# A change to a kernel

A Trainium2 kernel in raw Bass. Each change is traced through the code before it is run; then its result is given, and at the end why.

## The inputs

From the reference program:

~~~python
D_MODEL = 1024
BATCH = 1
SEQ = 256
DEPTH = 1
EPS = 1e-6
CHUNK = 128
SSD_INNER = D_MODEL
SSD_HEADDIM = 64
SSD_HEADS = SSD_INNER // SSD_HEADDIM
SSD_GROUPS = 2
SSD_STATE = 128
SSD_CONV = 4
SSD_CONV_DIM = SSD_INNER + 2 * SSD_GROUPS * SSD_STATE
LRU_WIDTH = D_MODEL
LRU_BLOCKS = 4
LRU_BLOCK = LRU_WIDTH // LRU_BLOCKS
LRU_CONV = 4
LRU_C = 8.0
RET_HEADS = 4
RET_QK_DIM = D_MODEL // (2 * RET_HEADS)
RET_V_DIM = D_MODEL // RET_HEADS
RET_WIDTH = RET_HEADS * RET_V_DIM
ROPE_BASE = 10000.0
FFN_DIM = 3 * D_MODEL
FFN_CONV = 3
N_BRANCHES = 3
IN_SPLITS = (SSD_INNER, SSD_CONV_DIM, SSD_HEADS, LRU_WIDTH, LRU_WIDTH,
             RET_HEADS * RET_QK_DIM, RET_HEADS * RET_QK_DIM, RET_WIDTH, RET_WIDTH,
             N_BRANCHES * D_MODEL)
IN_PROJ_DIM = sum(IN_SPLITS)
DEPTH_2 = 2
CTX_LEN = 256
GRID_W = 64
CONV_W = D_MODEL // 4
CONV_K = 31
MLSTM_DH = 64
MLSTM_W = D_MODEL // 4
MLSTM_HEADS = MLSTM_W // MLSTM_DH
MLSTM_CHUNK = 64
DIFF_DH = 64
Q_BLOCK = 128
def setup_inputs(seed=0):
    out = dict(first_inputs(seed))
    for name, value in second_inputs(seed + 1).items():
        if name != "x":
            out[name + "_2"] = value
    return out
def setup_inputs(seed=0):
    import zlib
    import numpy as np
    out = dict(_drawn_inputs(seed))
    spreads = {}
    factors = {'ssd_conv_b': 3.247,
     'ssd_norm': 4.365,
     'lru_b_a': 8.0,
     'lru_b_i': 8.0,
     'norm_ffn': 3.254,
     'ffn_conv_b': 4.229,
     'norm1_g_2': 5.349,
     'norm2_g_2': 4.538,
     'conv_b_2': 7.593,
     'conv_ln_g_2': 8.0,
     'conv_ln_b_2': 8.0,
     'mlstm_norm_g_2': 8.0,
     'diff_norm_g_2': 7.104,
     'final_g_2': 2.966}
    for name, (base, spread) in spreads.items():
        noise = np.random.default_rng([zlib.crc32(name.encode()), seed]).standard_normal(out[name].shape)
        drawn = base * np.exp(spread * noise) if base else spread * noise
        out[name] = jnp.asarray(drawn.astype(out[name].dtype))
    for name, factor in factors.items():
        out[name] = (out[name] * factor).astype(out[name].dtype)
    return out
~~~

## The kernel

This version passes the check below. Parts that the changes do not touch are left out, as marked.

~~~python
import math
from contextlib import ExitStack
import numpy as np
import concourse.bass as bass
from concourse import mybir
F32 = mybir.dt.float32
F32R = mybir.dt.float32r
U32 = mybir.dt.uint32
ALU = mybir.AluOpType
ACT = mybir.ActivationFunctionType
AX = mybir.AxisListType
P = 128
# ... lines 13 to 15 left out
TT = T // P
EPS = 1e-6
NS = 6
NH = 4
SLOT = D
# ... lines 21 to 24 left out
ML_H, ML_D = 4, 64
DF_H = 4
CONV_K = 31
PEER_H, TOPK, NK = 8, 16, 128
# ... lines 29 to 71 left out
    put(c, CONST, "iota", np.tile(i.astype(f), (P, 1)))
# ... lines 73 to 82 left out
        for row in (r, 64 + r):
# ... lines 84 to 87 left out
    put(c, CONST, "gather", np.tile(np.eye(32, 24, dtype=f), (4, 1)))
# ... lines 89 to 133 left out
    def link(ins):
        n[0] += 1
        ins.then_inc(sem, 1)
        eng.wait_ge(sem, n[0])
    return link
def build(nc, x, smalls, consts, mix_tables, tables, axial, w_in1, w_lru, w_br, w_o1, w_f1, w_f2, ada, w_in2,
          w_out2, w_q2, keys2, peer_u, peer_v, u_rows, v_rows, lam, out):
    ctx = ExitStack()
    with ctx:
# ... lines 143 to 148 left out
        SM = sb("SM", [P, N_SMALL])
        ones = sb("ones", [P, P])
        eps = sb("eps", [P, 8])
        MODS = sb("MODS", [P, LAYERS, 48, 2])
# ... lines 153 to 155 left out
        G, ring_hi = pair_of("ring_hi", [P, NH, SLOT])
# ... lines 157 to 160 left out
        arena = sb("arena", [P, n_arena])
        bank = [ctx.enter_context(nc.psum_tensor(f"bank{i}", [P, 512], F32)) for i in range(8)]
        w_ready = [ctx.enter_context(nc.semaphore(f"w_ready{i}")) for i in range(NS)]
        blocks_done = ctx.enter_context(nc.semaphore("blocks_done"))
        def cc(name):
            o, n = CONST[name]
            return CS[:, o:o + n]
# ... lines 168 to 314 left out
        rows_ = A.take(512)
# ... lines 316 to 346 left out
        Q0, V0, Z0, G0 = 21, 29, 37, 45
# ... lines 348 to 360 left out
        with Phase("x_hi", "x_lo", "first_lo", "squares", "sums", "a_root", "by_act", "by_dve", "scaled", "a_chain", "v_chain",
# ... lines 362 to 607 left out
            def _(dve):
# ... lines 609 to 623 left out
                def scale(b, rows=P):
# ... lines 625 to 627 left out
                def taps(b):
                    _, dst, i = kinds[b]
                    w, bias, nb = (("ssd_conv_w", "ssd_conv_b", 12) if dst is xbc else ("lru_conv_w", "lru_conv_b", 8))
# ... lines 631 to 634 left out
                    for j in range(1, 4):
                        tap = sm(w)[:, (3 - j) * nb + i:(3 - j) * nb + i + 1]
                        ins = dve.scalar_tensor_tensor(y[:, j:], ps[:, 0:T - j], tap, y[:, j:], ALU.mult, ALU.add)
# ... lines 638 to 813 left out
            def _(act):
# ... lines 815 to 835 left out
                def extras(b):
# ... lines 837 to 876 left out
                    if LRU0 <= b < LRU0 + 8:
# ... lines 878 to 882 left out
                        act.activation(r_g[:, o, :], bank[5 + o % 2][:, 0:T], ACT.Sigmoid,
                                       bias=sm("lru_b_a")[:, o:o + 1]).then_inc(a_gates, 1)
                        act.activation(i_g[:, o, :], bank[5 + o % 2][:, T:2 * T], ACT.Sigmoid,
                                       bias=sm("lru_b_i")[:, o:o + 1]).then_inc(a_gates, 1)
# ... lines 887 to 1079 left out
        with Phase("v_conv", "a_gelu", "by_dve", "v_chain", "a_hi", "p_lo", "sums", "a_root", "ctx_in", "f_high", "f_low") as (
# ... lines 1081 to 1116 left out
            def _(dve):
                link = linker(dve, v_chain)
                def scale(b):
# ... lines 1120 to 1152 left out
        with Phase("lam_in", "by_dve", "v_chain", "v_lam", "a_lam", "v_scale", "a_scale", "c_sq", "c_sum", "c_root", "c_normed",
# ... lines 1154 to 1194 left out
            def _(act):
# ... lines 1196 to 1206 left out
                for d in range(KT):
# ... lines 1208 to 1210 left out
                    act.activation(lat_sq[:, d, :], xl(d), ACT.Square, scale=fold_scale[:, d:d + 1]).then_inc(l_sq, 1)
                    act.activation(fin_sq[:, d, :], xl(d), ACT.Square, scale=D ** -0.5).then_inc(f_sq, 1)
                    if d == 2:
                        act.wait_ge(c_sum, 1)
                        act.activation(ctx_rs, bank[5][:, 0:T], ACT.Sqrt, bias=eps[:, 0:1]).then_inc(c_root, 1)
                    if 3 <= d < 5:
                        for kt in range(4 * d - 12, 4 * d - 8):
                            act.wait_ge(c_normed, kt + 1)
                            act.activation(XH[:, 0, kt, :], H[:, kt, 0, :], ACT.Identity,
                                           bias=MODS[:, 0, kt, 0:1]).then_inc(c_high, 1)
# ... lines 1221 to 1265 left out
        for l in range(LAYERS):
# ... lines 1267 to 1290 left out
            rows = 36
# ... lines 1292 to 1352 left out
            slots = 2 * nb + 4
# ... lines 1354 to 1378 left out
            with Phase("by_act", "by_dve", "padded", "tables_in", "v_tap", "a_hi", "a_soft", "v_state", "a_en",
# ... lines 1380 to 1406 left out
                def _(pe):
# ... lines 1408 to 1429 left out
                    def step(b, s, kt):
# ... lines 1431 to 1588 left out
                def _(act):
                    link = linker(act, a_chain)
                    def keep_values(s):
                        name, i = turn_at[s]
                        act.wait_ge(vt_ps, turned_by(s))
                        if name == "mv":
                            act.wait_ge(padded, 3)
                            act.activation(v_aug[:, :, 2 * i:2 * i + 2, 0:ML_D],
                                           bank[7][:, :].rearrange("p (t h e) -> p t h e", t=4, h=2), ACT.Copy).then_inc(a_vt, 1)
                        else:
                            act.activation(dv_tok[:, :, i * P:(i + 1) * P],
                                           bank[7][:, :].rearrange("p (t c) -> p t c", t=4), ACT.Copy).then_inc(a_vt, 1)
                    def evacuate(b):
# ... lines 1602 to 1611 left out
                        act.activation(dst, bank[bank_of(b)][:, a:], ACT.Sigmoid if name == "sig" else ACT.Copy,
                                       scale=ML_D ** -0.5 if name == "mk" else 1.0).then_inc(by_act, 1)
# ... lines 1614 to 1626 left out
                    def softmax(n):
# ... lines 1628 to 1630 left out
                        for s in range(2):
                            act.wait_ge(v_max, 2 * n + s + 1)
                            act.activation(E[:, n % 2, s, 0:nk], bank[5 + s][:, 0:nk], ACT.Exp,
                                           bias=stats[:, n % 2, s:s + 1], scale=0.125,
                                           accum_out=stats[:, n % 2, 2 + s:3 + s]).then_inc(a_exp, 1)
                    def keep_weights(n):
# ... lines 1637 to 1640 left out
                        act.activation(pT[:, n % 2, 0:nk], bank[7][:, 0:nk], ACT.Copy).then_inc(a_pt, 1)
# ... lines 1642 to 1648 left out
                    def between(s):
                        if s == conv_at[0] + 1:
                            for i in range(2):
                                act.wait_ge(v_cent, i + 1)
                                act.activation(csq[:, i, t0:], acc[:, i, t0:], ACT.Square, scale=T ** -0.5).then_inc(a_csq, 1)
                        if s == root_at:
                            act.wait_ge(var_ps, 1)
                            act.activation(crs[:, t0:], bank[conv_bank][:, t0:], ACT.Sqrt, bias=eps[:, 0:1]).then_inc(a_root, 1)
# ... lines 1657 to 1675 left out
                    act.activation(NR[:, 0:T], bank[4][:, 0:T], ACT.Sqrt, bias=lat_eps).then_inc(n_root, 1)
                    if not last:
                        act.activation(NR[:, T:], bank[6][:, 0:T], ACT.Sqrt, bias=eps[:, 0:1])
                    for kt in range(KT):
                        act.wait_ge(n_normed, kt + 1)
                        act.activation(XH[:, 1, kt, :], hl(kt), ACT.Identity, bias=mod[:, kt, 1:2]).then_inc(n_high, 1)
                    for b in range(nb):
# ... lines 1683 to 1688 left out
                        if b == 0:
# ... lines 1690 to 1692 left out
                            act.activation(Lt, Lt, ACT.Ln, bias=1.0).then_inc(a_soft, 1)
                        if b == 5:
# ... lines 1695 to 1697 left out
                            act.activation(stack_r[0:rows, :], Mx, ACT.Copy).then_inc(a_stack, 1)
                            act.activation(selm_r.rearrange("p a b c -> p (a b c)")[0:100],
                                           pT.rearrange("p a b -> p (a b)")[0:100], ACT.Copy).then_inc(a_stack, 1)
                            act.activation(En, En, ACT.Exp, scale=-1.0).then_inc(a_en, 1)
# ... lines 1702 to 1715 left out
                def _(dve):
# ... lines 1717 to 1766 left out
                    def tap(j):
                        k, i = divmod(j, 2)
# ... lines 1769 to 1776 left out
                    def keep_tokens():
                        dve.wait_ge(tok_ps, 1)
                        dve.tensor_copy(u_tok.rearrange("p a b -> p (a b)"), bank[4][:, 0:4 * rows])
                        link(dve.tensor_copy(en_tok.rearrange("p a b -> p (a b)"), bank[4][:, 4 * rows:8 * rows]))
                        dve.wait_ge(a_stack, 1)
                        dve.tensor_tensor(stack_r[64:100, :], Mx, stack_r[0:rows, :].bitcast(F32), ALU.subtract).then_inc(v_stack, 1)
                        dve.memset(rec, 0.0).then_inc(v_tok, 1)
                    def rope(h):
                        dve.wait_ge(tables_in, 32)
                        dve.wait_ge(rot_in, 64 * (h + 1))
                        for e, x in enumerate(qk(h)):
# ... lines 1788 to 1819 left out
                    def finish(h, d):
# ... lines 1821 to 1827 left out
                        rb = rec[:, d, a:4].unsqueeze(2).to_broadcast([P, tall, ML_D])
# ... lines 1829 to 1837 left out
                    def head(h, k):
# ... lines 1839 to 1842 left out
                        elif k < 2:
# ... lines 1844 to 1887 left out
                    def scale_heads():
# ... lines 1889 to 1891 left out
                        dve.tensor_tensor(hv, hv, ms[:, 4 * a:16].unsqueeze(2).to_broadcast([P, 4 * tall, ML_D]),
# ... lines 1893 to 1921 left out
                    for s in range(2 * NH, slots):
# ... lines 1923 to 1941 left out
                    for tt in range(a, 4):
                        y = yd[:, tt, :].rearrange("p (h e) -> p h e", h=DF_H)
                        dve.tensor_tensor(y, y, dmean[:, 4 * tt:4 * tt + 4].unsqueeze(2).to_broadcast([P, DF_H, P]),
# ... lines 1945 to 1957 left out
            if not last:
                A.at = 0
                R = A.take(2, T)
                S = A.take(NK, T)
                hotA = A.take(2, 4, P)
                hotB = A.take(2, 4, P)
                idx_u = A.take(T).bitcast(U32)
                share = A.take(T)
                act_ = A.take(PEER_H * TOPK)
                neg = A.take(T)
                late = A.take(4, T)
# ... lines 1969 to 1983 left out
                zsum = work.take(2, PEER_H)
                half = work.take(2, PEER_H, TOPK)
                cand2 = S2.rearrange("p i k -> p (i k)").rearrange("p (h k) -> p h k", k=256)
                rows_, cols_ = (R[:, i, :] for i in range(2))
                rs = NR[:, 0:T]
# ... lines 1989 to 1995 stand in the diff
                    return [q for q in range(QUADS) if first_row[q] == c]
                def built(c):
# ... lines 1998 to 2011 stand in the diff
                        stream(sp, 16 + 2 * NK)
                        sp.wait_ge(keys_in, 16)
# ... lines 2014 to 2031 stand in the diff
                            s, b = divmod(i, 8)
                            if i >= 4:
                                pe.wait_ge(by_q, i - 3)
                            product(pe, n0 + i, bank[4 + i % 4][:, 0:T], lambda kt: H[:, kt, s, :])
                        def scores(n):
# ... lines 2037 to 2065 left out
                        def build(q):
                            pe.wait_ge(v_hot, q + 1)
# ... lines 2068 to 2070 left out
                            for u in range(4):
                                mm = pe.matmul(bank[q % 4][:, u * P:(u + 1) * P], hotA[:, q % 2, u, :], hotB[:, q % 2, u, :],
                                               start=True, stop=True)
                            mm.then_inc(g_ps, 1)
# ... lines 2075 to 2096 left out
                        for c in range(NK):
                            for q in quads_at(c):
# ... lines 2099 to 2107 left out
                        pe.wait_ge(a_rest, QUADS)
                        pe.wait_ge(v_late, NK - G0)
# ... lines 2110 to 2112 left out
                    def _(act):
                        def keep_query(i):
                            act.wait_ge(blocks_done, n0 + i + 1)
                            act.activation(qT[:, i % 8, :], bank[4 + i % 4][:, 0:T], ACT.Copy).then_inc(by_q, 1)
                        def keep_tokens(n, i):
                            act.activation(H[:, 4 * n + 2 * i:4 * n + 2 * i + 2, 0, :],
                                           bank[2 * n + i][:, :].rearrange("p (a t) -> p a t", a=2), ACT.Copy).then_inc(a_xt, 1)
                        def keep_scores(n):
                            if n >= TT:
                                act.wait_ge(v_idx, n - TT + 1)
                            for b in range(4):
                                act.wait_ge(s_ps, 2 * n + b % 2 + 1)
                                act.activation(SC[n % TT][:, 8 * (b % 2) + b // 2:8 * (b % 2) + 8:2, :],
                                               bank[b][:, :].rearrange("p (h n) -> p h n", h=4), ACT.Copy).then_inc(a_s, 1)
                        def softmax(n):
                            act.wait_ge(v_diff, n + 1)
                            act.activation(top[n % TT], top[n % TT], ACT.Exp).then_inc(a_e, 1)
# ... lines 2130 to 2147 stand in the diff
                        def gelu(c):
                            act.wait_ge(blocks_done, n0 + u0 + c + 1)
                            act.activation(S[:, c, :], bank[4 + c % 4][:, 0:T], ACT.Gelu).then_inc(a_gelu, 1)
                        def gelu_late(c):
                            t = 4 * built(c)
                            act.wait_ge(blocks_done, n0 + u0 + c + 1)
                            if c >= G0 + 4:
                                act.wait_ge(v_late, c - G0 - 3)
                            g = act.activation(late[:, c % 4, 0:t], bank[4 + c % 4][:, 0:t], ACT.Gelu)
                            if t < T:
                                g = act.activation(S[:, c, t:], bank[4 + c % 4][:, t:T], ACT.Gelu)
                            g.then_inc(a_gelu, 1)
                        def keep_rest(q):
                            act.wait_ge(v_g, q + 1)
                            f = first_row[q]
                            act.activation(S[:, f:, 4 * q:4 * q + 4],
# ... lines 2164 to 2171 stand in the diff
                                           bias=mod[:, 24 + kt, 1:2]).then_inc(n_high, 1)
                            keep_query(kt)
                        act.wait_ge(xt_ps, 1)
                        for n in range(TT):
                            for i in range(2):
# ... lines 2177 to 2190 left out
                                keep_scores(3)
                            if c == 66:
                                softmax(2)
                        softmax(3)
                        keep_found(0)
# ... lines 2196 to 2212 stand in the diff
                        step = [0]
# ... lines 2214 to 2238 stand in the diff
                                credit[0] -= 1.45
                                if step[0] < until:
                                    spend()
                        def top16(n, src, scratch, val, idx, us, fill):
                            for i in range(n):
# ... lines 2244 to 2259 left out
                        def shares(n):
                            t = top[n % TT]
                            dst = share[:, n * PICKS:(n + 1) * PICKS] if n < TT else found[n - TT][:, 2, :]
# ... lines 2263 to 2265 left out
                            w = dve.tensor_tensor(dst.rearrange("p (h k) -> p h k", k=TOPK), t,
                                                  zsum[:, 0, :].unsqueeze(2).to_broadcast([P, PEER_H, TOPK]), ALU.mult)
# ... lines 2268 to 2271 left out
                        def search(n):
# ... lines 2273 to 2287 left out
                            link(dve.tensor_tensor(c4, bh[:, :, 0, :].unsqueeze(3).to_broadcast(wide),
                                                   bh[:, :, 1, :].unsqueeze(2).to_broadcast(wide), ALU.add))
# ... lines 2290 to 2293 left out
                            dve.tensor_tensor(t, t, zsum[:, 1, :].unsqueeze(2).to_broadcast([P, PEER_H, TOPK]),
# ... lines 2295 to 2299 left out
                            for side in range(2):
                                link(dve.tensor_tensor(c4, half[:, side, :, :].unsqueeze(3).to_broadcast(wide),
                                                       cc("iota16").unsqueeze(1).unsqueeze(1).to_broadcast(wide), ALU.is_equal))
                                fill(2.2)
                                link(dve.tensor_tensor(c24, c4, ih[:, :, side, :].unsqueeze(2).to_broadcast(wide), ALU.mult))
# ... lines 2305 to 2308 left out
                            if n < TT:
                                dve.scalar_tensor_tensor(idx_u[:, n * PICKS:(n + 1) * PICKS], dst[:, 0, :], float(NK),
                                                         dst[:, 1, :], ALU.mult, ALU.add).then_inc(v_idx, 1)
                                dve.wait_ge(v_idx, n + 1)
                        def hit_rows(q):
                            if q >= 2:
# ... lines 2315 to 2321 stand in the diff
                            dve.wait_ge(a_gelu, f)
                            w = S[:, 0:f, 4 * q:4 * q + 4]
                            dve.tensor_tensor(w, w, bank[q % 4][:, :].rearrange("p (t k) -> p k t", t=4)[:, 0:f, :],
                                              ALU.mult).then_inc(v_g, 1)
                        def gate_late(c):
# ... lines 2327 to 2329 left out
                            dve.tensor_tensor(S[:, c, 0:t], S[:, c, 0:t], late[:, c % 4, 0:t], ALU.mult).then_inc(v_late, 1)
                        link(dve.reciprocal(rs, rs))
                        for kt in range(KT):
                            dve.scalar_tensor_tensor(H[:, kt, 1, :], X[:, kt, 1, :], mod[:, 32 + kt, 1:2], rs,
                                                     ALU.mult, ALU.mult).then_inc(n_normed, 1)
                        for n in range(2 * TT):
                            search(n)
# ... lines 2337 to 2354 stand in the diff
                used[0] += 16 + 2 * NK
                y_tok = flat[:, 116 * T:116 * T + TT * D].rearrange("p (t d) -> p t d", t=TT)
                y_sq = flat[:, 72 * T:80 * T].rearrange("p (k t) -> p k t", t=T)
                c_sq = flat[:, 80 * T:88 * T].rearrange("p (k t) -> p k t", t=T)
                c_rs = flat[:, 88 * T:89 * T]
                c_gain, c_shift = MODS[:, l + 1, 8:16, 0:1], MODS[:, l + 1, 0:8, 0:1]
                n0 = used[0]
                with Phase("a_y", "ct_ps", "t_ps", "v_x", "first_hi", "first_lo", "c_squares", "y_squares", "c_sum", "c_root",
# ... lines 2363 to 2395 left out
                    def _(act):
                        for c in range(2):
                            for t in range(TT):
                                act.activation(y_tok[:, t, c * 512:(c + 1) * 512], bank[2 * t + c][:, :],
                                               ACT.Copy).then_inc(a_y, 1)
                        for kt in range(KT):
                            act.wait_ge(v_x, kt + 1)
                            act.activation(c_sq[:, kt, :], X[:, kt, 0, :], ACT.Square, scale=D ** -0.5).then_inc(c_squares, 1)
                        for m in range(NH):
                            high(act, n0, m, first_hi)
                        for kt in range(KT):
                            act.wait_ge(v_x, KT + kt + 1)
                            act.activation(y_sq[:, kt, :], X[:, kt, 1, :], ACT.Square, scale=D ** -0.5).then_inc(y_squares, 1)
                        act.wait_ge(c_sum, 1)
                        act.activation(c_rs, bank[5][:, 0:T], ACT.Sqrt, bias=eps[:, 0:1]).then_inc(c_root, 1)
                        for kt in range(KT):
                            act.wait_ge(c_normed, kt + 1)
                            act.activation(XH[:, 0, kt, :], H[:, kt, 0, :], ACT.Identity, bias=c_shift[:, kt, :]).then_inc(c_high, 1)
# ... lines 2414 to 2431 left out
            else:
# ... lines 2433 to 2435 left out
                R = A.take(2, T)
                S = A.take(NK, T)
                W_hi, W_lo = (nc.alloc_sbuf_tensor_at(f"w_{part}{l}{s}", [P, 4, T], F32R,
                                                      offset=arena_at + 4 * (A.at + i * 4 * T))
                              for i, part in enumerate(("high", "low")))
                hotA = A.take(2, 4, P)
                hotB = A.take(2, 4, P)
                late = A.take(4, T)
# ... lines 2444 to 2458 left out
                rows_, cols_ = (R[:, i, :] for i in range(2))
                rs = R[:, 0, :]
                wts = SM[:, 0:T]
                n0 = used[0]
                u0, v0 = 8, 8 + NK
                C0, G0, QUADS = 48, 50, T // 4
                first_row = [G0 + q * (NK - G0) // QUADS for q in range(QUADS)]
                def quads_at(c):
                    return [q for q in range(QUADS) if first_row[q] == c]
                def built(c):
                    return sum(f <= c for f in first_row)
                with Phase("keys_in", "by_q", "s_ps", "a_s", "v_read", "v_diff", "a_e", "v_found", "t_ps", "a_t",
                           "v_chain", "a_hi", "p_lo", "a_gelu", "v_col", "v_hot", "a_hot", "g_ps", "v_g", "a_rest", "v_late", "v_ulo", "v_lo", "a_whi",
                           "v_w", "n_normed", "n_high", "n_low") as (
                        block, keys_in, by_q, s_ps, a_s, v_read, v_diff, a_e, v_found, t_ps, a_t,
                        v_chain, a_hi, p_lo, a_gelu, v_col, v_hot, a_hot, g_ps, v_g, a_rest, v_late, v_ulo, v_lo, a_whi, v_w,
# ... lines 2475 to 2495 left out
                    def _(pe):
# ... lines 2497 to 2530 left out
                        def build(q):
                            pe.wait_ge(v_hot, q + 1)
                            if q >= 4:
                                pe.wait_ge(a_rest, q - 3)
                            for u in range(4):
                                mm = pe.matmul(bank[q % 4][:, u * P:(u + 1) * P], hotA[:, q % 2, u, :], hotB[:, q % 2, u, :],
                                               start=True, stop=True)
                            mm.then_inc(g_ps, 1)
# ... lines 2539 to 2605 left out
                    def _(act):
                        def high(m, it=None):
# ... lines 2608 to 2610 left out
                            act.activation(ring_hi[:, m % NH, :], ring[:, (n0 + m) % NS, :], ACT.Copy).then_inc(a_hi, 1)
                        def gelu(c, it=None):
                            act.wait_ge(blocks_done, turns(it, n0 + u0 + c + 1))
                            row = S[:, c, :] if it is None else S[:, bass.ds(it * 12 + c, 1), :].rearrange("p a t -> p (a t)")
                            act.activation(row, bank[4 + c % 4][:, 0:T], ACT.Gelu).then_inc(a_gelu, 1)
                            high(u0 + c + NH, it)
                        def keep_scores(n):
                            for b in range(4):
                                act.wait_ge(s_ps, 2 * n + b % 2 + 1)
                                act.activation(SC[n][:, 8 * (b % 2) + b // 2:8 * (b % 2) + 8:2, :],
                                               bank[b][:, :].rearrange("p (h n) -> p h n", h=4), ACT.Copy).then_inc(a_s, 1)
# ... lines 2622 to 2624 left out
                        def keep_found(n):
# ... lines 2626 to 2628 left out
                            act.activation(wts[:, n * P:(n + 1) * P], bank[0][:, 256:384], ACT.Copy).then_inc(a_t, 1)
                        for kt in range(KT):
                            act.wait_ge(n_normed, kt + 1)
                            act.activation(x_hi_[:, kt, :], H[:, kt, s, :], ACT.Identity,
                                           bias=mod[:, 24 + kt, s:s + 1]).then_inc(n_high, 1)
                        for b in range(8):
                            act.wait_ge(blocks_done, n0 + b + 1)
                            act.activation(qT[:, b, :], bank[4 + b % 4][:, 0:T], ACT.Copy).then_inc(by_q, 1)
# ... lines 2637 to 2655 left out
                        def gelu_late(c):
                            t = 4 * built(c)
                            act.wait_ge(blocks_done, n0 + u0 + c + 1)
                            if c >= G0 + 4:
                                act.wait_ge(v_late, c - G0 - 3)
                            if t:
                                g = act.activation(late[:, c % 4, 0:t], bank[4 + c % 4][:, 0:t], ACT.Gelu)
                            if t < T:
                                g = act.activation(S[:, c, t:], bank[4 + c % 4][:, t:T], ACT.Gelu)
                            g.then_inc(a_gelu, 1)
                            high(u0 + c + NH)
                        def keep_rest(q):
                            act.wait_ge(v_g, q + 1)
                            f = first_row[q]
                            act.activation(S[:, f:, 4 * q:4 * q + 4],
                                           bank[q % 4][:, :].rearrange("p (t k) -> p k t", t=4)[:, f:, :],
                                           ACT.Copy).then_inc(a_rest, 1)
                        def weights(c, it=None):
# ... lines 2674 to 2676 left out
                            act.activation(W_hi[:, c % 4, :], w, ACT.Copy).then_inc(a_whi, 1)
                        for c in range(C0, NK):
                            if c == NK - 1:
                                act.wait_ge(g_ps, QUADS)
                                act.wait_ge(v_g, QUADS)
# ... lines 2682 to 2686 left out
                        act.wait_ge(v_late, NK - G0)
# ... lines 2688 to 2704 left out
                    def _(dve):
# ... lines 2706 to 2769 left out
                        def hit_keys(q):
                            if q >= 2:
                                dve.wait_ge(g_ps, q - 1)
                            r = slice(4 * q, 4 * q + 4)
                            dve.tensor_tensor(hotB[:, q % 2, :, :], cc("iota").unsqueeze(1).to_broadcast([P, 4, P]),
                                              cols_[:, r].unsqueeze(2).to_broadcast([P, 4, P]), ALU.is_equal).then_inc(v_col, 1)
                        def weigh_keys(q):
                            r = slice(4 * q, 4 * q + 4)
                            dve.tensor_tensor(hotA[:, q % 2, :, :], cc("iota").unsqueeze(1).to_broadcast([P, 4, P]),
                                              rows_[:, r].unsqueeze(2).to_broadcast([P, 4, P]), ALU.is_equal)
                            dve.wait_ge(v_col, q + 1)
                            dve.tensor_tensor(hotB[:, q % 2, :, :], hotB[:, q % 2, :, :],
                                              wts[:, r].unsqueeze(2).to_broadcast([P, 4, P]), ALU.mult).then_inc(v_hot, 1)
                        def gate(q):
                            f = first_row[q]
                            dve.wait_ge(g_ps, q + 1)
# ... lines 2786 to 2788 left out
                            dve.tensor_tensor(w, w, o, ALU.mult).then_inc(v_g, 1)
                        def gate_late(c):
# ... lines 2791 to 2793 left out
                            dve.tensor_tensor(S[:, c, 0:t], S[:, c, 0:t], late[:, c % 4, 0:t], ALU.mult).then_inc(v_late, 1)
# ... lines 2795 to 2853 left out
                with Phase("a_y", "t_ps", "v_x", "y_squares") as (block, a_y, t_ps, v_x, y_squares):
# ... lines 2855 to 2858 left out
                    def _(act):
                        for c in range(2):
                            for t in range(TT):
                                act.activation(y_tok[:, t, c * 512:(c + 1) * 512], bank[2 * t + c][:, :],
                                               ACT.Copy).then_inc(a_y, 1)
                        for kt in range(KT):
                            act.wait_ge(v_x, kt + 1)
                            act.activation(y_sq[:, kt, :], X[:, kt, s, :], ACT.Square, scale=D ** -0.5).then_inc(y_squares, 1)
# ... lines 2867 to 2888 left out
        with Phase("f_root", "f_chain", "f_normed", "stored") as (block, f_root, f_chain, f_normed, stored):
            @block.scalar
            def _(act):
                act.activation(rs, bank[4][:, 0:T], ACT.Sqrt, bias=eps[:, 0:1]).then_inc(f_root, 1)
# ... lines 2893 to 2968 left out
        for row, k in ((0, 0), (64, 1), (32, 2), (96, 3)):
# ... lines 2970 to 3004 left out
~~~

## The check

Each version is built for the chip and then run in the instruction-level simulator with its race detector on. The run must end, and the outputs must be finite and agree with the reference within bounds. A version can fail by a data race, a semaphore race, a deadlock, NaN or inf, wrong values, a read of memory that it has not written, or a refusal by the build. The simulator fills memory that was never written with NaN and refuses most reads of bytes that still belong to an earlier tile. The race detector takes semaphore waits and drains, with what follows from them, as order. Queue order serves between TensorE's matmuls and transposes, except in the row-tile case below; on another engine it does not order a compute instruction's write after an earlier compute instruction's read, whatever the distance. It also counts as data races, when nothing orders them, two engines on one PSUM bank and 32-partition quadrant, reads included; two matmuls from different row tiles of one tiling mode into one bank and quadrant; and two Pool instructions in which different Q7 cores both read or both write the same 16 partitions, the cores being counted from each operand's start partition. A wait on an engine's compute instruction covers its earlier compute instructions. Most reads of SBUF or PSUM bytes last written under another tensor's name are refused, padding included.

## Change 1, to the kernel above

~~~diff
--- before.py
+++ after.py
@@ -1989,7 +1989,9 @@
                 wts = SM[:, 0:T]
                 QUADS = T // 4
                 PICKS = PEER_H * TOPK
-                STEPS = TT * 2 * PICKS
+                STEPS = 3 * PICKS
+                PER_BLOCK = 2
+                FIRST = PICKS + 4
                 G0 = 88
                 first_row = [G0 + q * (NK - G0) // QUADS for q in range(QUADS)]
                 def quads_at(c):
@@ -1998,14 +2000,32 @@
                     return sum(f <= c for f in first_row)
                 n0 = used[0]
                 u0, v0 = 16, 16 + NK
+                LATE_SLOTS = FIRST + PER_BLOCK * (NK - G0 + 1)
+                picks = [late[:, 3, 0:PICKS], act_]
+                slots = [G[:, i, :] for i in range(NH)]
+                slots += [hotA.rearrange("p a b c -> p (a b c)"), hotB.rearrange("p a b c -> p (a b c)"),
+                          late.rearrange("p a t -> p (a t)")]
                 def tokens(n):
                     return H[:, 4 * n:4 * n + 4, 0, :]
+                def slot_of(j):
+                    if j < PICKS:
+                        return j % NH
+                    return j % 2 if j < LATE_SLOTS else (0, 1, 4, 5, 6)[(j - LATE_SLOTS) % 5]
+                def sharers(j):
+                    return [x for x in range(j) if slot_of(x) == slot_of(j)]
+                def landed(j):
+                    return 16 * (len(sharers(j)) + 1)
+                def value_slot(i):
+                    return 2 + i % 2
+                def value_landed(i):
+                    return 16 * (PICKS // NH + i // 2 + 1)
                 with Phase("keys_in", "by_q", "n_normed", "n_high", "xt_ps", "a_xt", "s_ps", "a_s", "v_read", "v_diff", "a_e",
                            "a_far", "a_rest", "v_late", "v_idx", "v_found", "t_ps", "a_t", "v_chain", "a_gelu", "a_col", "v_hot",
-                           "g_ps", "v_g", "spent", "a_act", "g_in0", "g_in1", "g_in2", "g_in3") as (
+                           "g_ps", "v_g", "spent", "a_act", "v_wt", "scaled", "added", "g_in0", "g_in1", "g_in2", "g_in3", "g_in4",
+                           "g_in5", "g_in6") as (
                         block, keys_in, by_q, n_normed, n_high, xt_ps, a_xt, s_ps, a_s, v_read, v_diff, a_e,
                         a_far, a_rest, v_late, v_idx, v_found, t_ps, a_t, v_chain, a_gelu, a_col, v_hot,
-                        g_ps, v_g, spent, a_act, *g_in):
+                        g_ps, v_g, spent, a_act, v_wt, scaled, added, *g_in):
                     @block.sync
                     def _(sp):
                         sp.dma_start(KK.rearrange("p a b -> p (a b)"), keys2[l]).then_inc(keys_in, 16)
@@ -2014,18 +2034,48 @@
                     @block.gpsimd
                     def _(pool):
                         def gather(j):
-                            n, k = divmod(j, 2 * PICKS)
-                            rows = u_rows if k < PICKS else v_rows
-                            c = n * PICKS + k % PICKS
-                            if k == 0:
-                                pool.wait_ge(v_idx, n + 1)
-                            if j >= NH:
-                                pool.wait_ge(spent, j - NH + 1)
+                            c = min(j // PICKS, 1) * PICKS + j % PICKS
+                            if j % PICKS == 0 and j < 2 * PICKS:
+                                pool.wait_ge(v_idx, j // PICKS + 1)
+                            if j == LATE_SLOTS:
+                                pool.wait_ge(g_ps, QUADS)
+                                pool.wait_ge(v_late, NK - G0)
+                            if sharers(j):
+                                pool.wait_ge(spent, sharers(j)[-1] + 1)
                             pool.indirect_dma_start(
-                                G[:, j % NH, :], None, rows,
-                                bass.IndirectOffsetOnAxis(ap=idx_u[:, c:c + 1], axis=0)).then_inc(g_in[j % NH], 16)
-                        for j in range(STEPS):
+                                slots[slot_of(j)], None, u_rows if j < 2 * PICKS else v_rows,
+                                bass.IndirectOffsetOnAxis(ap=idx_u[:, c:c + 1], axis=0)).then_inc(g_in[slot_of(j)], 16)
+                        def gather_value(i):
+                            if i < 2:
+                                pool.wait_ge(spent, PICKS - 1 + i)
+                            elif i == 2:
+                                pool.wait_ge(scaled, 1)
+                            else:
+                                pool.wait_ge(added, i - 2)
+                            pool.indirect_dma_start(
+                                slots[value_slot(i)], None, v_rows,
+                                bass.IndirectOffsetOnAxis(ap=idx_u[:, i:i + 1], axis=0)).then_inc(g_in[value_slot(i)], 16)
+                        def add_value(i):
+                            pool.wait_ge(scaled, i + 1)
+                            if i >= 2:
+                                pool.wait_ge(added, i - 1)
+                            rows = slots[value_slot(i)].rearrange("p (a t) -> p a t", a=4)
+                            pool.tensor_tensor(tokens(0), tokens(0), rows, ALU.add).then_inc(added, 1)
+                        for j in range(PICKS + 2):
                             gather(j)
+                        for i in range(2):
+                            gather_value(i)
+                        for j in range(PICKS + 2, FIRST + PER_BLOCK):
+                            gather(j)
+                        for i in range(PICKS):
+                            j = FIRST + PER_BLOCK * (i + 1)
+                            for k in range(j, min(j + PER_BLOCK, STEPS)):
+                                gather(k)
+                            if i:
+                                add_value(i)
+                            if i + 2 < PICKS:
+                                gather_value(i + 2)
+                        assert FIRST + PER_BLOCK * (PICKS + 1) >= STEPS
                     @block.tensor
                     def _(pe):
                         def query(i):
@@ -2130,18 +2180,26 @@
                         def keep_found(n):
                             act.wait_ge(t_ps, n + 1)
                             act.activation(rows_[:, n * P:(n + 1) * P], bank[0][:, 0:128], ACT.Copy)
-                            act.activation(cols_[:, n * P:(n + 1) * P], bank[0][:, 128:256], ACT.Copy, scale=-1.0)
+                            act.activation(cols_[:, n * P:(n + 1) * P], bank[0][:, 128:256], ACT.Copy)
                             act.activation(neg[:, n * P:(n + 1) * P], bank[0][:, 256:384], ACT.Copy, scale=-1.0)
                             act.activation(wts[:, n * P:(n + 1) * P], bank[0][:, 256:384], ACT.Copy).then_inc(a_t, 1)
+                        def scale_value(i):
+                            rows = slots[value_slot(i)].rearrange("p (a t) -> p a t", a=4)
+                            act.wait_ge(g_in[value_slot(i)], value_landed(i))
+                            if i == 0:
+                                act.wait_ge(v_wt, 1)
+                            act.activation(tokens(0) if i == 0 else rows, rows, ACT.Copy,
+                                           scale=share[:, i:i + 1]).then_inc(scaled, 1)
                         def weighted_keys(q):
                             if q >= 2:
                                 act.wait_ge(g_ps, q - 1)
-                            for u in range(4):
+                            for u in range(2):
                                 t = 4 * q + u
-                                act.activation(hotB[:, q % 2, u, :], cc("iota"), ACT.Abs, bias=cols_[:, t:t + 1]).then_inc(a_far, 1)
-                            for u in range(4):
+                                act.activation(hotB[:, q % 2, u, :], cc("iota"), ACT.Abs, bias=cols_[:, t:t + 1],
+                                               scale=-1.0).then_inc(a_far, 1)
+                            for u in range(2):
                                 t = 4 * q + u
-                                act.wait_ge(a_far, t + 1)
+                                act.wait_ge(a_far, 2 * q + u + 1)
                                 w = act.activation(hotB[:, q % 2, u, :], hotB[:, q % 2, u, :], ACT.Relu, bias=wts[:, t:t + 1],
                                                    scale=neg[:, t:t + 1])
                             w.then_inc(a_col, 1)
@@ -2164,8 +2222,8 @@
                                            bank[q % 4][:, :].rearrange("p (t k) -> p k t", t=4)[:, f:, :],
                                            ACT.Copy).then_inc(a_rest, 1)
                         def gelu_picks(n):
-                            act.wait_ge(spent, n * 2 * PICKS + PICKS)
-                            act.activation(act_, act_, ACT.Gelu).then_inc(a_act, 1)
+                            act.wait_ge(spent, (n + 1) * PICKS)
+                            act.activation(picks[n], picks[n], ACT.Gelu).then_inc(a_act, 1)
                         for kt in range(KT):
                             act.wait_ge(n_normed, kt + 1)
                             act.activation(H[:, kt, 1, :], H[:, kt, 1, :], ACT.Identity,
@@ -2196,17 +2254,21 @@
                         keep_found(1)
                         act.wait_ge(a_t, TT)
                         gelu_picks(0)
+                        weighted_keys(0)
+                        weighted_keys(1)
                         for c in range(FREE, G0):
                             gelu(c)
-                        weighted_keys(0)
-                        weighted_keys(1)
                         for c in range(G0, NK):
-                            gelu_late(c)
                             for q in quads_at(c):
                                 keep_rest(q)
                                 if q + 2 < QUADS:
                                     weighted_keys(q + 2)
-                        gelu_picks(1)
+                            gelu_late(c)
+                            scale_value(c - G0)
+                        for i in range(NK - G0, PICKS):
+                            scale_value(i)
+                            if FIRST + PER_BLOCK * i == 2 * PICKS:
+                                gelu_picks(1)
                     @block.vector
                     def _(dve):
                         link = linker(dve, v_chain)
@@ -2214,25 +2276,27 @@
                         credit = [0.0]
                         def spend():
                             j = step[0]
-                            n, k = divmod(j, 2 * PICKS)
-                            c = k % PICKS
-                            if k == PICKS:
-                                pick_weights(n)
-                            rows = G[:, j % NH, :].rearrange("p (a t) -> p a t", a=4)
-                            dve.wait_ge(g_in[j % NH], 16 * (j // NH + 1))
-                            if k < PICKS:
+                            n, k = min(j // PICKS, 1), j % PICKS
+                            if j == 2 * PICKS:
+                                pick_weights(1)
+                            rows = slots[slot_of(j)].rearrange("p (a t) -> p a t", a=4)
+                            w = share[:, PICKS + k:PICKS + k + 1]
+                            dve.wait_ge(g_in[slot_of(j)], landed(j))
+                            if j < 2 * PICKS:
                                 ins = dve.tensor_tensor_reduce(rows, rows, tokens(n), 1.0, 0.0, ALU.mult, ALU.add,
-                                                               act_[:, c:c + 1])
-                            elif k == PICKS:
-                                ins = dve.tensor_scalar(tokens(n), rows, act_[:, c:c + 1], None, ALU.mult)
+                                                               picks[n][:, k:k + 1])
+                            elif k == 0:
+                                ins = dve.tensor_scalar(tokens(1), rows, w, None, ALU.mult)
                             else:
                                 dve.wait_ge(spent, j)
-                                ins = dve.scalar_tensor_tensor(tokens(n), rows, act_[:, c:c + 1], tokens(n), ALU.mult, ALU.add)
+                                ins = dve.scalar_tensor_tensor(tokens(1), rows, w, tokens(1), ALU.mult, ALU.add)
                             ins.then_inc(spent, 1)
                             step[0] += 1
                         def pick_weights(n):
+                            w = share[:, n * PICKS:(n + 1) * PICKS]
                             dve.wait_ge(a_act, n + 1)
-                            link(dve.tensor_tensor(act_, act_, share[:, n * PICKS:(n + 1) * PICKS], ALU.mult))
+                            dve.tensor_tensor(w, w, picks[n], ALU.mult).then_inc(v_wt, 1)
+                            dve.wait_ge(v_wt, n + 1)
                         def tick(us, until=PICKS):
                             credit[0] += us
                             while credit[0] >= 1.45:
@@ -2315,7 +2379,12 @@
                                 dve.wait_ge(g_ps, q - 1)
                             r = slice(4 * q, 4 * q + 4)
                             dve.tensor_tensor(hotA[:, q % 2, :, :], cc("iota").unsqueeze(1).to_broadcast([P, 4, P]),
-                                              rows_[:, r].unsqueeze(2).to_broadcast([P, 4, P]), ALU.is_equal).then_inc(v_hot, 1)
+                                              rows_[:, r].unsqueeze(2).to_broadcast([P, 4, P]), ALU.is_equal)
+                            for u in (2, 3):
+                                t = 4 * q + u
+                                ins = dve.tensor_scalar(hotB[:, q % 2, u, :], cc("iota"), cols_[:, t:t + 1], wts[:, t:t + 1],
+                                                        ALU.is_equal, ALU.mult)
+                            ins.then_inc(v_hot, 1)
                         def gate(q):
                             f = first_row[q]
                             dve.wait_ge(g_ps, q + 1)
@@ -2337,18 +2406,25 @@
                         while step[0] < PICKS:
                             spend()
                         shares(2 * TT - 1)
+                        for _ in range(2):
+                            spend()
                         dve.wait_ge(a_t, TT)
                         hit_rows(0)
                         hit_rows(1)
+                        pick_weights(0)
+                        while step[0] < FIRST:
+                            spend()
                         for c in range(G0, NK):
-                            for q in quads_at(c):
+                            for n, q in enumerate(quads_at(c)):
                                 gate(q)
                                 if q + 2 < QUADS:
                                     hit_rows(q + 2)
-                                spend()
+                                if n < PER_BLOCK:
+                                    spend()
                             if c > G0:
                                 gate_late(c - 1)
-                            spend()
+                            while step[0] < FIRST + PER_BLOCK * (c - G0 + 1):
+                                spend()
                         gate_late(NK - 1)
                         while step[0] < STEPS:
                             spend()
~~~

### Trace

1. The hunks, in order.
- Constants: `STEPS = 3 * PICKS` = 384, `PER_BLOCK` = 2, `FIRST` = 132.
- New names: `LATE_SLOTS`, `picks` (`late[:, 3, 0:128]` and `act_`), seven `slots` (four of `G`, then hotA, hotB, late), slot helpers, semaphores v_wt, scaled, added, g_in4 to g_in6.
- Pool: gathers reordered; `gather_value` and `add_value` are new.
- Scalar: cols_ loses its sign, `scale_value` is new, `weighted_keys` does two of four tokens, order changed around `gelu_late`, `gelu_picks` moved.
- Vector: `spend`, `pick_weights`, `hit_rows` (tokens 2 and 3 of hotB) and the main loop.

2. Sizes. T = 256, so TT = 2, QUADS = 64 and NK - G0 = 40; LATE_SLOTS = 132 + 2*41 = 214. A slot is D = 1024 floats; hotA and hotB are 2*4*128 = 1024 and late is 4*256 = 1024. No arena growth. Six more semaphores take this phase to 37.

3. Do the gather counts match? Slot 0 serves j = 0, 4, ..., 124, so `landed(124)` = 16*32 = 512; j = 128 gives 528. Slot 2 serves 32 gathers, then values; `value_landed(0)` = 16*33 = 528, `value_landed(2)` = 544. A reused slot waits `spent` of its last sharer + 1, and that spend had itself waited for g_in. One DMA per semaphore is in flight, as the Trainium skill's DMA page asks (an intermediate count does not say which bytes landed). Counts agree.

4. Value-slot reuse. `gather_value(0)` waits spent 127, j = 126 being slot 2's last; `gather_value(1)` waits 128, j = 127 in slot 3. i = 2 waits scaled 1, since value 0 is read only by `scale_value(0)`. i = 3 waits added 1, which is `add_value(1)`; in general added i-2 is `add_value(i-2)`. Closed.

5. Slots 4 to 6 overwrite live buffers? First uses are j = 216, 217, 218, behind `if j == LATE_SLOTS`, which waits g_ps 64 (every build has read hotA and hotB) and v_late 40 (every `gate_late` has read late). The scalar and vector writers of those buffers precede those counts through the builds and gates.

6. `picks[0]` lies in late row 3, which `gelu_late(91)` writes with no v_late wait, since 91 < G0 + 4. Can that hit `pick_weights(0)` still reading? The scalar queue passes `scale_value(0)` at c = 88, with `act.wait_ge(v_wt, 1)`, and v_wt is incremented by that very read. Closed. The 128 columns are all written by spends 0 to 127 before `gelu_picks(0)`, which waits spent 128.

7. tokens(0). Vector reads end at spend 127, before v_wt 1; `scale_value(0)` then writes it. `add_value(1)` waits scaled 2; from i = 2 it waits added i-1, so each Pool read-modify-write follows the completion of the earlier one. Row i in its slot is scaled in place after g_in, then read by Pool after scaled i+1. Each Q7 core touches the same partitions in operands and output, and all are SBUF, so legal.

8. tokens(1). At j = 256 `pick_weights(1)` waits a_act 2, which follows spent 256, so all reads are complete before the `tensor_scalar` write. From 257 on, `dve.wait_ge(spent, j)` orders the chain. share is written in place and v_wt is waited before use; columns 0:128 and 128:256 are disjoint.

9. Keys. hotB tokens 0, 1 come from scalar, 2, 3 from vector, disjoint bytes. |col - iota| is the old distance; `a_far` now counts two per quad, waited at 2q+u+1. The vector form gives wts where iota equals col, with two fp32 pointer scalars. hotB reuse in `hit_rows` is behind `g_ps, q - 1`. `build` prints only the v_hot wait; the a_col wait falls in lines 2068 to 2070.

10. Deadlock at the start. Pool needs spent 125 and 126 for gathers 128, 129, then 127 and 128 for values; vector reaches 128 unaided, then spends 128 and 129. It next waits a_act 1, and scalar issues `gelu_picks(0)` before weighted_keys and the gelus. Gathers 132 and 133 need spent 131 and 132; vector reaches 132 by FIRST. Moves on.

11. Middle trip, c = 88 + i. Vector needs gathers up to 133 + 2i, issued in Pool trip i-1 and at i = 0 before the loop; Pool gets there past `add_value(i-2)`, needing scaled i-1, which scalar gives at c-2. Scalar at c needs `gather_value(i)` in Pool trip i-2, whose gathers need spent 130 + 2i; vector ends c-1 at 132 + 2i. keep_rest before gelu_late: `gate(q)` needs a_gelu f = c, that is `gelu_late(c-1)`, already issued. No cycle. Quads per c are one or two, so steps stay on target and the loop ends at 212.

12. Last trips. Pool trip 40 waits v_late 40, needing gelu_late(127), which precedes scale_value(39); values through 41 are already issued. `gelu_picks(1)`: 132 + 2*62 = 256, after `scale_value(62)`. `gather_value(62)` is in Pool trip 60 behind gather 255, whose sharer 250 needs no a_act. Spend 256 then follows. Gathers 382, 383 come in trip 124; the assert gives 390 >= 384.

13. Is the last `add_value(127)` ordered before the next phase? Nothing waits on added 127 in the printed lines. The next phase reads banks at once in `a_y` copies with no wait on the matmuls, so phases are separated at their end; the mechanism itself is unprinted.

14. `ACT.Copy` with a per-partition `scale=share[:, i:i + 1]` is a new combination in the printed lines. The Trainium skill's ScalarE page allows scale as a [128,1] pointer for activations, though the ScalarE activation tables page notes special operand handling for Copy. Unknown but no printed refusal.

15. Weighing. No fault follows from printed lines. The riskiest new access is the late-row reuse by picks[0], closed by the v_wt wait in `scale_value(0)`; next the hotA/hotB/late gathers, closed by g_ps and v_late at LATE_SLOTS. The residual doubt is the Copy scale operand and the phase end. The forecast is a pass.

Verdict before the run: it passes the check (chance of passing: 78 in 100).

### Result

The version passed the check. It also gave the right result on a Trainium2 chip.

## Why change 1 passed

A near version failed with a data race:

~~~text
RaceCondition: Single-core race (core 0)
READ(arena) without proper synchronization with prior op WRITE(arena) which is DVE instruction #1983, but this READ is only synchronized with DVE instructions through #1982.
Prior Instruction I-19667 : DVE TENSOR_TENSOR_REDUCE wait:S[g_in0]>=528 out=[dt.float32@ring_hi_set:[[4096, 128], [1, 1024]], dt.float32@arena_set+35840:[[37248, 128], [1, 1]]] in=[dt.float32@ring_hi_set:[[4096, 128], [1, 1024]], dt.float32@H_set+2048:[[4096, 128], [512, 4], [1, 256]], 0, 1] isa_opcode=175 verify=True op_name=TENSOR_TENSOR_REDUCE rd1_en=True subdim=0 shape=CustomDveShape.STT imm2=0.0 row=1 perf_max=0 stateful=False 
[cut]
~~~

From that version to this one:

~~~diff
--- before.py
+++ after.py
@@ -2002,4 +2002,5 @@
                 u0, v0 = 16, 16 + NK
                 LATE_SLOTS = FIRST + PER_BLOCK * (NK - G0 + 1)
+                picks = [late[:, 3, 0:PICKS], act_]
                 slots = [G[:, i, :] for i in range(NH)]
                 slots += [hotA.rearrange("p a b c -> p (a b c)"), hotB.rearrange("p a b c -> p (a b c)"),
@@ -2223,5 +2224,5 @@
                         def gelu_picks(n):
                             act.wait_ge(spent, (n + 1) * PICKS)
-                            act.activation(act_, act_, ACT.Gelu).then_inc(a_act, 1)
+                            act.activation(picks[n], picks[n], ACT.Gelu).then_inc(a_act, 1)
                         for kt in range(KT):
                             act.wait_ge(n_normed, kt + 1)
@@ -2267,5 +2268,5 @@
                         for i in range(NK - G0, PICKS):
                             scale_value(i)
-                            if FIRST + PER_BLOCK * (i - 5) < 2 * PICKS <= FIRST + PER_BLOCK * (i - 4):
+                            if FIRST + PER_BLOCK * i == 2 * PICKS:
                                 gelu_picks(1)
                     @block.vector
@@ -2284,5 +2285,5 @@
                             if j < 2 * PICKS:
                                 ins = dve.tensor_tensor_reduce(rows, rows, tokens(n), 1.0, 0.0, ALU.mult, ALU.add,
-                                                               act_[:, k:k + 1])
+                                                               picks[n][:, k:k + 1])
                             elif k == 0:
                                 ins = dve.tensor_scalar(tokens(1), rows, w, None, ALU.mult)
@@ -2295,5 +2296,5 @@
                             w = share[:, n * PICKS:(n + 1) * PICKS]
                             dve.wait_ge(a_act, n + 1)
-                            dve.tensor_tensor(w, w, act_, ALU.mult).then_inc(v_wt, 1)
+                            dve.tensor_tensor(w, w, picks[n], ALU.mult).then_inc(v_wt, 1)
                             dve.wait_ge(v_wt, n + 1)
                         def tick(us, until=PICKS):
~~~

The place most easily broken is the second set of dot products starting before the first set's Gelu. After `shares(2 * TT - 1)` the vector queue runs `spend()` for j = 128 and 129, ahead of `pick_weights(0)`, so nothing makes those writes wait for `gelu_picks(0)`. That instruction waits only `spent` ≥ 128.

The line that keeps this right is `picks = [late[:, 3, 0:PICKS], act_]`: n = 0 uses the late row and n = 1 uses `act_`.

The near version put both sets in `act_`. Its message fits: the write waits `S[g_in0]>=528`, which is j = 128 (16 × 33), and its accumulator output is one column of the arena. The reader is not named; likely it is the Gelu over `act_`, ordered only through DVE #1982, one short of #1983. The message gives the rule: a read needs synchronization with the earlier write.

In the kernel before the change one buffer sufficed, because n = 1's products came after all of n = 0's value steps, and `pick_weights(0)` had waited `a_act` before those.

The borrowed row is free again before `gelu_late(91)`: `scale_value(0)`, earlier on the scalar queue, waits `v_wt` ≥ 1, set by the instruction that reads `picks[0]`.

The trace in hindsight. The forecast was right. Step 6 decided it: it closes the late-row reuse by the `v_wt` wait and puts the first set in the late row. No step asks why two buffers are needed, although step 10 notes that the vector engine "spends 128 and 129" before the Gelu result is awaited; that is the near version's fault.

Step 2 is false: "takes this phase to 37" should be 36 semaphores; `block` is not one. Step 10 is false: "It next waits a_act 1"; `dve.wait_ge(a_t, TT)` and both `hit_rows` come first.

Step 9 guesses that the `a_col` wait is in left-out lines, and step 13 leaves the phase end unprinted. The pass shows no fault from either in this run, nor from step 14's Copy scale operand; it does not show where the wait or the phase end is coded. Step 11's "that is `gelu_late(c-1)`" is false at c = 88, where the count 88 comes from `gelu(87)`; that is issued earlier still, so its conclusion holds.

To carry over. When a change starts a second batch of results before another engine has finished with the first, check whether both batches share a buffer, and if a borrowed buffer separates them, which wait frees it before its next writer.
